# Value projection moved out of the convolution and row-store stages into the split-precision gate GEMM, computed token-major, with its evacuation, stores and buffers

A Trainium2 kernel in raw Bass, reviewed for correctness before it was run.

## The reference

~~~python
import jax, jax.numpy as jnp
from jax import lax
import numpy as np
D_MODEL = 1024
BATCH = 1
SEQ = 1024
DEPTH = 1
DEC_BATCH = 8
DEC_SEQ = 8
PAST_LEN = 4096
PAGE_SIZE = 128
N_MEM = 256
D_CONV = 512
CONV_WIDTH = 31
N_HEADS = 8
HEAD_DIM = 64
D_ATT = N_HEADS * HEAD_DIM
N_IDX_HEADS = 8
IDX_DIM = 64
TOPK_MAX = 256
MEM_HEADS = 4
MEM_HEAD_DIM = 128
D_MEM = MEM_HEADS * MEM_HEAD_DIM
N_BRANCH = 3
D_FF = -(-8 * D_MODEL // (3 * 256)) * 256
Q_BLOCK = 128
EPS = 1e-6
NEG = -1e30
SPLITS = [2 * D_CONV, D_ATT, D_ATT, D_ATT, N_IDX_HEADS * IDX_DIM, IDX_DIM, N_IDX_HEADS, D_MEM, N_BRANCH * D_MODEL]
D_IN = sum(SPLITS)
kernel_name = 'hybrid_conv_dsa_mem_decoder_step'
def rmsnorm(x, g):
    xf = x.astype(jnp.float32)
    y = xf * lax.rsqrt(jnp.mean(xf * xf, axis=-1, keepdims=True) + EPS)
    return (y * g.astype(jnp.float32)).astype(x.dtype)
def layernorm(x, g, b):
    xf = x.astype(jnp.float32)
    mu = jnp.mean(xf, axis=-1, keepdims=True)
    xc = xf - mu
    y = xc * lax.rsqrt(jnp.mean(xc * xc, axis=-1, keepdims=True) + EPS)
    return (y * g.astype(jnp.float32) + b.astype(jnp.float32)).astype(x.dtype)
def branch_inputs(x, g_mix, w_in):
    n, t = x.shape[:2]
    z = rmsnorm(x, g_mix) @ w_in
    offs = np.cumsum(SPLITS)[:-1].tolist()
    glu, q, k, v, qi, ki, wi, qm, gates = jnp.split(z, offs, axis=-1)
    ga, gb = jnp.split(glu, 2, axis=-1)
    u = ga * jax.nn.sigmoid(gb)
    q = q.reshape(n, t, N_HEADS, HEAD_DIM)
    k = k.reshape(n, t, N_HEADS, HEAD_DIM)
    v = v.reshape(n, t, N_HEADS, HEAD_DIM)
    qi = qi.reshape(n, t, N_IDX_HEADS, IDX_DIM)
    qm = qm.reshape(n, t, MEM_HEADS, MEM_HEAD_DIM)
    gates = jax.nn.sigmoid(gates).reshape(n, t, N_BRANCH, D_MODEL)
    return u, q, k, v, qi, ki, wi, qm, gates
def conv_branch(u_ext, w_dw, b_dw, g_ln, b_ln, w_out):
    c = lax.conv_general_dilated(u_ext, w_dw[:, None, :], window_strides=(1,), padding='VALID',
                                 dimension_numbers=('NWC', 'WIO', 'NWC'), feature_group_count=D_CONV)
    c = jax.nn.silu(layernorm(c + b_dw, g_ln, b_ln))
    return c @ w_out
def indexer_scores(qi, wi, ki):
    dots = jnp.einsum('nthd,nld->nthl', qi, ki).astype(jnp.float32) * (IDX_DIM ** -0.5)
    return jnp.einsum('nth,nthl->ntl', wi.astype(jnp.float32) * (N_IDX_HEADS ** -0.5), jax.nn.relu(dots))
def select_keys(scores, qpos, n_sel):
    L = scores.shape[-1]
    causal = jnp.arange(L)[None, None, :] <= qpos[None, :, None]
    _, idx = lax.top_k(jnp.where(causal, scores, NEG), n_sel)
    valid = idx <= qpos[None, :, None]
    return idx, valid
def sparse_attend(q, kg, vg, valid):
    s = jnp.einsum('nthd,ntkhd->nthk', q, kg).astype(jnp.float32) * (HEAD_DIM ** -0.5)
    s = jnp.where(valid[:, :, None, :], s, NEG)
    p = jax.nn.softmax(s, axis=-1).astype(vg.dtype)
    return jnp.einsum('nthk,ntkhd->nthd', p, vg)
_gather_rows = jax.vmap(lambda a, i: a[i])
def dsa_prompt(q, k, v, qi, ki, wi):
    b, s = q.shape[:2]
    n_sel = min(TOPK_MAX, s // 4)
    nb = s // Q_BLOCK
    def blocks(a):
        return jnp.swapaxes(a.reshape((b, nb, Q_BLOCK) + a.shape[2:]), 0, 1)
    def one_block(args):
        qb, qib, wib, bi = args
        qpos = bi * Q_BLOCK + jnp.arange(Q_BLOCK)
        idx, valid = select_keys(indexer_scores(qib, wib, ki), qpos, n_sel)
        return sparse_attend(qb, _gather_rows(k, idx), _gather_rows(v, idx), valid)
    out = lax.map(one_block, (blocks(q), blocks(qi), blocks(wi), jnp.arange(nb)))
    return jnp.swapaxes(out, 0, 1).reshape(q.shape)
def dsa_sample(q, k_new, v_new, qi, ki_new, wi, cache_k, cache_v, cache_idx_k, page_table):
    n, t = q.shape[:2]
    past = page_table.shape[1] * PAGE_SIZE
    n_sel = min(TOPK_MAX, (past + t) // 4)
    ki_past = cache_idx_k[page_table].reshape(n, past, IDX_DIM)
    ki_all = jnp.concatenate([ki_past, ki_new], axis=1)
    qpos = past + jnp.arange(t)
    idx, valid = select_keys(indexer_scores(qi, wi, ki_all), qpos, n_sel)
    in_past = (idx < past)[..., None, None]
    pidx = jnp.minimum(idx, past - 1)
    phys = _gather_rows(page_table, pidx // PAGE_SIZE)
    off = pidx % PAGE_SIZE
    nidx = jnp.clip(idx - past, 0, t - 1)
    kg = jnp.where(in_past, cache_k[phys, off], _gather_rows(k_new, nidx))
    vg = jnp.where(in_past, cache_v[phys, off], _gather_rows(v_new, nidx))
    return sparse_attend(q, kg, vg, valid)
def mem_kv(mem, g, w):
    n, m = mem.shape[:2]
    mk, mv = jnp.split(rmsnorm(mem, g) @ w, 2, axis=-1)
    return mk.reshape(n, m, MEM_HEADS, MEM_HEAD_DIM), mv.reshape(n, m, MEM_HEADS, MEM_HEAD_DIM)
def mem_attend(q, mk, mv):
    s = jnp.einsum('nthd,nmhd->nhtm', q, mk).astype(jnp.float32) * (MEM_HEAD_DIM ** -0.5)
    p = jax.nn.softmax(s, axis=-1).astype(mv.dtype)
    return jnp.einsum('nhtm,nmhd->nthd', p, mv)
def merge_and_ffn(x, oc, oa, om, gates, w_att_out, w_mem_out, w_out, g_ffn, w_ffn_in, w_ffn_out):
    n, t = x.shape[:2]
    oa = oa.reshape(n, t, D_ATT) @ w_att_out
    om = om.reshape(n, t, D_MEM) @ w_mem_out
    m = gates[:, :, 0] * oc + gates[:, :, 1] * oa + gates[:, :, 2] * om
    x = x + m @ w_out
    a, b = jnp.split(rmsnorm(x, g_ffn) @ w_ffn_in, 2, axis=-1)
    return x + (jax.nn.silu(a) * b) @ w_ffn_out
def setup_inputs(seed: int = 0) -> dict:
    key = jax.random.key(seed)
    ks = jax.random.split(key, 32)
    f32 = jnp.float32
    n_pages = PAST_LEN // PAGE_SIZE
    n_used = DEC_BATCH * n_pages
    n_phys = n_used + max(1, n_used // 4)
    def nrm(k, shape, scale=1.0):
        return jax.random.normal(k, shape, f32) * scale
    def gain(k, shape):
        return 1.0 + 0.05 * jax.random.normal(k, shape, f32)
    page_table = jax.random.permutation(ks[0], n_phys)[:n_used].reshape(DEC_BATCH, n_pages).astype(jnp.int32)
    return {
        'x_prompt': nrm(ks[1], (BATCH, SEQ, D_MODEL)),
        'x_sample': nrm(ks[2], (DEC_BATCH, DEC_SEQ, D_MODEL)),
        'mem_prompt': nrm(ks[3], (BATCH, N_MEM, D_MODEL)),
        'cache_conv': nrm(ks[4], (DEPTH, DEC_BATCH, CONV_WIDTH - 1, D_CONV), 0.5),
        'cache_k': nrm(ks[5], (DEPTH, n_phys, PAGE_SIZE, N_HEADS, HEAD_DIM)),
        'cache_v': nrm(ks[6], (DEPTH, n_phys, PAGE_SIZE, N_HEADS, HEAD_DIM)),
        'cache_idx_k': nrm(ks[7], (DEPTH, n_phys, PAGE_SIZE, IDX_DIM)),
        'cache_mem_k': nrm(ks[8], (DEPTH, DEC_BATCH, N_MEM, MEM_HEADS, MEM_HEAD_DIM)),
        'cache_mem_v': nrm(ks[9], (DEPTH, DEC_BATCH, N_MEM, MEM_HEADS, MEM_HEAD_DIM)),
        'page_table': page_table,
        'g_mix': gain(ks[10], (DEPTH, D_MODEL)),
        'w_in': nrm(ks[11], (DEPTH, D_MODEL, D_IN), D_MODEL ** -0.5),
        'w_conv_dw': nrm(ks[12], (DEPTH, CONV_WIDTH, D_CONV), CONV_WIDTH ** -0.5),
        'b_conv_dw': nrm(ks[13], (DEPTH, D_CONV), 0.02),
        'g_conv_ln': gain(ks[14], (DEPTH, D_CONV)),
        'b_conv_ln': nrm(ks[15], (DEPTH, D_CONV), 0.02),
        'w_conv_out': nrm(ks[16], (DEPTH, D_CONV, D_MODEL), D_CONV ** -0.5),
        'w_att_out': nrm(ks[17], (DEPTH, D_ATT, D_MODEL), D_ATT ** -0.5),
        'g_mem': gain(ks[18], (DEPTH, D_MODEL)),
        'w_mem_kv': nrm(ks[19], (DEPTH, D_MODEL, 2 * D_MEM), D_MODEL ** -0.5),
        'w_mem_out': nrm(ks[20], (DEPTH, D_MEM, D_MODEL), D_MEM ** -0.5),
        'w_out': nrm(ks[21], (DEPTH, D_MODEL, D_MODEL), D_MODEL ** -0.5),
        'g_ffn': gain(ks[22], (DEPTH, D_MODEL)),
        'w_ffn_in': nrm(ks[23], (DEPTH, D_MODEL, 2 * D_FF), D_MODEL ** -0.5),
        'w_ffn_out': nrm(ks[24], (DEPTH, D_FF, D_MODEL), D_FF ** -0.5),
        'g_final': gain(ks[25], (D_MODEL,)),
    }
def reference(x_prompt, x_sample, mem_prompt, cache_conv, cache_k, cache_v, cache_idx_k, cache_mem_k, cache_mem_v,
              page_table, g_mix, w_in, w_conv_dw, b_conv_dw, g_conv_ln, b_conv_ln, w_conv_out, w_att_out, g_mem,
              w_mem_kv, w_mem_out, w_out, g_ffn, w_ffn_in, w_ffn_out, g_final):
    xp, xs = x_prompt, x_sample
    b = xp.shape[0]
    conv_p, k_p, v_p, ik_p, mk_p, mv_p = [], [], [], [], [], []
    conv_s, k_s, v_s, ik_s = [], [], [], []
    for l in range(DEPTH):
        u, q, k, v, qi, ki, wi, qm, gates = branch_inputs(xp, g_mix[l], w_in[l])
        u_ext = jnp.concatenate([jnp.zeros((b, CONV_WIDTH - 1, D_CONV), u.dtype), u], axis=1)
        oc = conv_branch(u_ext, w_conv_dw[l], b_conv_dw[l], g_conv_ln[l], b_conv_ln[l], w_conv_out[l])
        oa = dsa_prompt(q, k, v, qi, ki, wi)
        mk, mv = mem_kv(mem_prompt, g_mem[l], w_mem_kv[l])
        om = mem_attend(qm, mk, mv)
        xp = merge_and_ffn(xp, oc, oa, om, gates, w_att_out[l], w_mem_out[l], w_out[l], g_ffn[l], w_ffn_in[l], w_ffn_out[l])
        conv_p.append(u_ext[:, -(CONV_WIDTH - 1):])
        k_p.append(k)
        v_p.append(v)
        ik_p.append(ki)
        mk_p.append(mk)
        mv_p.append(mv)
        u, q, k, v, qi, ki, wi, qm, gates = branch_inputs(xs, g_mix[l], w_in[l])
        u_ext = jnp.concatenate([cache_conv[l].astype(u.dtype), u], axis=1)
        oc = conv_branch(u_ext, w_conv_dw[l], b_conv_dw[l], g_conv_ln[l], b_conv_ln[l], w_conv_out[l])
        oa = dsa_sample(q, k, v, qi, ki, wi, cache_k[l], cache_v[l], cache_idx_k[l], page_table)
        om = mem_attend(qm, cache_mem_k[l], cache_mem_v[l])
        xs = merge_and_ffn(xs, oc, oa, om, gates, w_att_out[l], w_mem_out[l], w_out[l], g_ffn[l], w_ffn_in[l], w_ffn_out[l])
        conv_s.append(u_ext[:, -(CONV_WIDTH - 1):])
        k_s.append(k)
        v_s.append(v)
        ik_s.append(ki)
    y_prompt = rmsnorm(xp, g_final)
    y_sample = rmsnorm(xs, g_final)
    conv_state_prompt = jnp.stack(conv_p)
    k_prompt = jnp.stack(k_p)
    v_prompt = jnp.stack(v_p)
    idx_k_prompt = jnp.stack(ik_p)
    mem_k_prompt = jnp.stack(mk_p)
    mem_v_prompt = jnp.stack(mv_p)
    conv_state_sample = jnp.stack(conv_s)
    k_sample = jnp.stack(k_s)
    v_sample = jnp.stack(v_s)
    idx_k_sample = jnp.stack(ik_s)
    return (y_prompt, y_sample, conv_state_prompt, k_prompt, v_prompt, idx_k_prompt, mem_k_prompt, mem_v_prompt,
            conv_state_sample, k_sample, v_sample, idx_k_sample)
_drawn_inputs = setup_inputs
def setup_inputs(seed=0):
    import zlib
    import numpy as np
    out = dict(_drawn_inputs(seed))
    spreads = {}
    factors = {'b_conv_dw': 4.23, 'g_conv_ln': 2.88, 'b_conv_ln': 7.965}
    for name, (base, spread) in spreads.items():
        noise = np.random.default_rng([zlib.crc32(name.encode()), seed]).standard_normal(out[name].shape)
        drawn = base * np.exp(spread * noise) if base else spread * noise
        out[name] = __import__('jax').numpy.asarray(drawn.astype(out[name].dtype))
    for name, factor in factors.items():
        out[name] = (out[name] * factor).astype(out[name].dtype)
    return out
~~~

## The kernel before

This version passed the check below.

Parts that the change does not touch are left out, as marked.

~~~python
from contextlib import ExitStack, contextmanager
import concourse.bass as bass
from concourse import mybir
F32 = mybir.dt.float32
F32R = mybir.dt.float32r
BF16 = mybir.dt.bfloat16
I32 = mybir.dt.int32
ALU = mybir.AluOpType
ACT = mybir.ActivationFunctionType
AX = mybir.AxisListType.X
P = 128
D = 1024
KD = D // P
NB3 = 3
SEQ = 1024
NSEQ, TDEC = 8, 8
NS = NSEQ * TDEC
NT = SEQ + NS
QB = SEQ // P
PAST, PAGE = 4096, 128
NPAGE = PAST // PAGE
NPHYS = 320
DC, CW = 512, 31
KC = DC // P
HEADS, HD = 8, 64
DA = HEADS * HD
IDXD = 64
MH, MD = 4, 128
NMEM = 256
DFF = 2816
KF = DFF // P
FFN_PARTS = [(0, 6), (6, 6), (12, 6), (18, 4)]
TOPK = 256
EPS = 1e-6
NPARAM = 4 * KD + 3 * KC
NEG = -1e30
SPANS = [(0, 384), (384, 384), (768, 320)]
O_GLU, O_Q, O_K, O_V, O_QI = 0, 1024, 1536, 2048, 2560
O_KI, O_WI, O_QM, O_G = 3072, 3136, 3144, 3656
Z_Q, Z_K, Z_QI, Z_C = 0, 4, 8, 12
ZT_V, ZT_OM = 0, 4
S_OM, S_C = 0, 4
class Memory:
    def __init__(self, nc, io):
        self.nc = nc
        self.x_prompt, self.x_sample, self.mem_prompt, self.cache_conv = (io[n] for n in (
# ... lines 47 to 65 left out
class Link:
    def __init__(self, eng, sem):
        self.eng, self.sem, self.n = eng, sem, 0
    def __call__(self, ins):
# ... lines 70 to 72 left out
class RmsNorm:
    def __init__(self, m, name, src, dst, gain, chunks, spans, sq, rstd, banks, src_ready=None):
        self.m, self.src, self.dst, self.gain, self.chunks, self.spans = m, src, dst, gain, chunks, spans
        self.sq, self.rstd, self.banks, self.src_ready = sq, rstd, banks, src_ready
# ... lines 77 to 113 left out
class SplitRmsNorm(RmsNorm):
    def __init__(self, m, name, src, hi, lo, gain, chunks, spans, sq, rstd, banks):
        RmsNorm.__init__(self, m, name, src, sq, gain, chunks, spans, sq, rstd, banks)
        self.hi, self.lo = hi, lo
        self.hi_done, self.lo_done = m.sem(name + "_hi"), m.sem(name + "_lo")
    def act(self, act):
        RmsNorm.act(self, act)
        for c in range(self.chunks):
            act.wait_ge(self.done, c + 1)
            self.m.nc.scalar.copy(self.hi[:, c, :], self.sq[:, c % 2, 0:self.n]).then_inc(self.hi_done, 1)
    def pool(self, pool):
        for c in range(self.chunks):
# ... lines 126 to 142 left out
                                           scalar=self.gain[:, c:c + 1], in1=self.rstd[:, 0:n],
                                           op0=ALU.mult, op1=ALU.mult).then_inc(self.done, 1)
class Segment:
    def __init__(self, rounds, kc, slab, hi, lo, ready=()):
        self.rounds, self.kc, self.slab, self.hi, self.lo, self.ready = rounds, kc, slab, hi, lo, ready
class SplitGemm:
    def __init__(self, m, ctx, name, segments, kc):
        self.m, self.segments = m, segments
        def sb(n, dt):
            return ctx.enter_context(m.nc.sbuf_tensor(name + n, [P, 2, kc, P], dt))
# ... lines 153 to 158 left out
    def sync(self, sp):
        for g, r0 in zip(self.segments, self.first):
            with rounds(sp, 0, g.rounds) as r:
                for s in range(2):
                    sp.wait_ge(self.lo_done, r * 2 + (2 * r0 + s + 1))
                    sp.dma_start(self.raw[:, s, 0:g.kc, :], g.slab(r, s)).then_inc(self.w_in[s], 16)
    def round_hi(self, act, g, r, r0, s):
        act.wait_ge(self.w_in[s], r * 16 + (r0 + 1) * 16)
        act.wait_ge(self.full[s], r * 3 + (3 * r0 + 3))
        self.m.nc.scalar.copy(self.w_hi[:, s, 0:g.kc, :], self.raw[:, s, 0:g.kc, :]).then_inc(self.hi_done, 1)
    def scalar(self, act, evacs):
        for s in range(2):
# ... lines 171 to 184 left out
    def gpsimd(self, pool):
# ... lines 186 to 188 left out
        for g, r0 in zip(self.segments, self.first):
            with rounds(pool, 0, g.rounds) as r:
                for s in range(2):
                    pool.wait_ge(self.hi_done, r * 2 + (2 * r0 + s + 1))
                    self.m.nc.gpsimd.tensor_tensor(self.w_lo[:, s, 0:g.kc, :], self.raw[:, s, 0:g.kc, :],
                                                   self.w_hi[:, s, 0:g.kc, :], ALU.subtract).then_inc(self.lo_done, 1)
    def tensor(self, pe):
        nc = self.m.nc
        for g, r0 in zip(self.segments, self.first):
            for sem, value in g.ready:
                pe.wait_ge(sem, value)
            with rounds(pe, 0, g.rounds) as r:
                for s in range(2):
                    pe.wait_ge(self.lo_done, r * 2 + (2 * r0 + s + 3))
                    for n, (a, w) in enumerate(SPANS):
                        pe.wait_ge(self.emptied[s], r * 3 + (3 * r0 + n + 1))
                        out = self.m.B[3 * s + n][:, 0:w]
                        for k in range(g.kc):
                            nc.tensor.matmul(out, self.w_hi[:, s, k, :], g.hi[:, k, a:a + w], start=(k == 0), stop=False)
                            nc.tensor.matmul(out, self.w_hi[:, s, k, :], g.lo[:, k, a:a + w], start=False, stop=False)
                            mm = nc.tensor.matmul(out, self.w_lo[:, s, k, :], g.hi[:, k, a:a + w], start=False,
                                                  stop=(k == g.kc - 1))
                        mm.then_inc(self.full[s], 1)
    def wait_full(self, eng, r, s, r0, n):
        eng.wait_ge(self.full[s], r * 3 + (3 * r0 + n + 4))
@contextmanager
def rounds(eng, start, end):
    if end - start == 1:
        yield start
    elif end > start:
        with eng.Fori(start, end) as i:
            yield i
def wcols(w, c0, n):
    return w.rearrange("(k p) n -> p k n", p=P)[:, :, bass.ds(c0, n)]
def stage_constants(nc, m):
# ... lines 224 to 226 left out
    with nc.Block() as block:
# ... lines 228 to 243 left out
        def _(dve):
            dve.wait_ge(s_const, 15)
            nc.vector.tensor_scalar(m.bigident[:, :], m.ident[:, :], -NEG, None, ALU.mult).then_inc(s_const, 1)
            nc.vector.tensor_scalar(m.trib[:, :], m.tri[:, :], 1.0 / -NEG, None, ALU.mult).then_inc(s_const, 1)
            dve.wait_ge(s_turned, 1)
# ... lines 249 to 260 left out
        def _(pe):
            pe.wait_ge(s_const, 15)
            pe.wait_ge(m.gains_in, 16 * 8)
            nc.tensor.transpose(m.B[0][:, 0:NPARAM], m.param_rows[:, :], m.ident[0:NPARAM, 0:NPARAM]).then_inc(s_turned, 1)
def stage_inputs(nc, m):
    with ExitStack() as ctx:
        xin = ctx.enter_context(nc.sbuf_tensor("xin", [P, 3, D], F32))
        sq = ctx.enter_context(nc.sbuf_tensor("x_sq", [P, 2, NT], F32))
        rstd = ctx.enter_context(nc.sbuf_tensor("x_rstd", [P, NT], F32))
# ... lines 270 to 275 left out
        with nc.Block() as block:
            @block.sync
            def _(sp):
                for t, (a, w) in enumerate(tiles):
                    if t >= 3:
                        sp.wait_ge(turned, 2 * (t - 2))
                    src = m.x_prompt[a:a + w, :] if a < SEQ else m.x_sample[:, :]
                    sp.dma_start(xin[0:w, t % 3, :], src).then_inc(x_in[t % 3], 16)
# ... lines 284 to 288 left out
            def _(pe):
                for t, (a, w) in enumerate(tiles):
                    pe.wait_ge(x_in[t % 3], 16 * (t // 3 + 1))
                    for g in range(2):
                        if t >= 2:
                            pe.wait_ge(ev_act if g == 0 else ev_dve, t - 1)
                        bank = m.B[(2 * t + g) % 4]
                        for k in range(4):
                            mm = nc.tensor.transpose(bank[:, k * P:k * P + w],
                                                     xin[0:w, t % 3, (4 * g + k) * P:(4 * g + k + 1) * P],
                                                     m.ident[0:w, 0:w])
                        mm.then_inc(turned, 1)
                norm.pe(pe)
            def evac(eng, copy, g, done):
                for t, (a, w) in enumerate(tiles):
                    eng.wait_ge(turned, 2 * t + g + 1)
                    bank = m.B[(2 * t + g) % 4][:, :].rearrange("p (k n) -> p k n", k=4)[:, :, 0:w]
                    copy(xT[:, 4 * g:4 * g + 4, a:a + w], bank).then_inc(done, 1)
            @block.scalar
            def _(act):
# ... lines 309 to 318 left out
def project(nc, m, name, slab_of, n_iter, dst_chunk, per=4, spans=SPANS, src=None, dst=None):
# ... lines 320 to 326 left out
    with ExitStack() as ctx:
        ring = ctx.enter_context(nc.sbuf_tensor(name + "_ring", [P, per, KD, 2 * P], F32))
        with nc.Block() as block:
            @block.sync
            def _(sp):
                for s in range(per):
                    sp.dma_start(ring[:, s], slab_of(s)).then_inc(w_in[s], 16)
                if n_iter > 1:
                    with rounds(sp, 1, n_iter) as i:
                        for s in range(per):
                            sp.wait_ge(full[1], ((i - 1) * per + s + 1) * ns)
                            sp.dma_start(ring[:, s], slab_of(i * per + s)).then_inc(w_in[s], 16)
            @block.tensor
# ... lines 340 to 370 left out
def stage_memory_kv(nc, m, mkvT, mkv):
    with ExitStack() as ctx:
        memx = ctx.enter_context(nc.sbuf_tensor("memx", [P, 2, D], F32))
        memT = ctx.enter_context(nc.sbuf_tensor("memT", [P, KD, NMEM], F32))
        sq = ctx.enter_context(nc.sbuf_tensor("mem_sq", [P, 2, NMEM], F32))
        rstd = ctx.enter_context(nc.sbuf_tensor("mem_rstd", [P, NMEM], F32))
# ... lines 377 to 427 left out
def stage_memory_attention(nc, m, mkvT, mkv):
# ... lines 429 to 431 left out
    with ExitStack() as ctx:
        ck = ctx.enter_context(nc.sbuf_tensor("memc_k", [P, 2, 2, 512], F32))
        cv = ctx.enter_context(nc.sbuf_tensor("memc_v", [P, 2, 2, 512], F32))
        ckT = ctx.enter_context(nc.sbuf_tensor("memc_kT", [P, 4, NMEM], F32))
        prob = ctx.enter_context(nc.sbuf_tensor("mem_prob", [P, 2, MH, NMEM], F32))
        pT = ctx.enter_context(nc.sbuf_tensor("mem_probT", [P, MH, 2, P], F32))
        top = ctx.enter_context(nc.sbuf_tensor("mem_top", [P, 2, 4], F32))
        total = ctx.enter_context(nc.sbuf_tensor("mem_total", [P, 2, 4], F32))
# ... lines 440 to 554 left out
def stage_conv(nc, m):
    UL = CW - 1
    with ExitStack() as ctx:
        u = ctx.enter_context(nc.sbuf_tensor("u_prompt", [P, KC, UL + SEQ], F32))
        us = ctx.enter_context(nc.sbuf_tensor("u_sample", [P, KC, NSEQ, UL + TDEC], F32))
        wdw = ctx.enter_context(nc.sbuf_tensor("w_dw", [P, KC, CW], F32))
# ... lines 561 to 565 left out
        HR = 4 * UL
        with ExitStack() as ring_ctx:
            wdr = ring_ctx.enter_context(nc.sbuf_tensor("w_dw_rows", [CW, DC], F32))
            hist = ring_ctx.enter_context(nc.sbuf_tensor("conv_hist", [P, 2, DC], F32))
            utok = ring_ctx.enter_context(nc.sbuf_tensor("u_tok", [P, 2, DC], F32))
            sg = ring_ctx.enter_context(nc.sbuf_tensor("sigmoid_b", [P, 3, 384], F32))
            ring = ring_ctx.enter_context(nc.sbuf_tensor("glu_ring", [P, 2, KD, 2, P], F32))
            with nc.Block() as block:
                @block.sync
                def _(sp):
# ... lines 576 to 579 left out
                    for j in range(KC):
                        if j >= 2:
                            sp.wait_ge(s_a, 3 * (j - 1))
                        for ab in range(2):
                            sp.dma_start(ring[:, j % 2, :, ab, :], wcols(m.w_in, O_GLU + ab * DC + j * P, P)
                                         ).then_inc(w_in[j % 2], 16)
                    sp.dma_start(m.o_cs[:, 0:UL - TDEC, :], m.cache_conv[:, TDEC:UL, :]).then_inc(stored, 16)
                    sp.wait_ge(s_te, 5)
                    for s in range(NSEQ):
                        sp.dma_start(m.o_cs[s, UL - TDEC:UL, :], utok[s * TDEC:(s + 1) * TDEC, 1, :]).then_inc(stored, 16)
                    sp.dma_start(m.o_cp[:, :], utok[P - UL:P, 0, :]).then_inc(stored, 16)
                    sp.wait_ge(stored, 16 * (NSEQ + 2))
                @block.tensor
                def _(pe):
# ... lines 594 to 605 left out
                    for j in range(KC):
                        pe.wait_ge(w_in[j % 2], 32 * (j // 2 + 1))
                        for ab in (1, 0):
                            for n, (a, w) in enumerate(SPANS):
                                if j >= 1:
                                    pe.wait_ge(s_sg if ab else s_u, 3 * (j - 1) + n + 1)
                                for k in range(KD):
                                    mm = nc.tensor.matmul(m.B[3 * ab + n][:, 0:w], ring[:, j % 2, k, ab, :],
                                                          m.hT[:, k, a:a + w], start=(k == 0), stop=(k == KD - 1))
                                mm.then_inc(s_b if ab else s_a, 1)
                    pe.wait_ge(s_u, 3 * KC)
                    pe.wait_ge(s_te, 3)
# ... lines 618 to 667 left out
        sq = ctx.enter_context(nc.sbuf_tensor("conv_sq", [P, 2, NT], F32))
        rstd = ctx.enter_context(nc.sbuf_tensor("conv_rstd", [P, NT], F32))
        tap, s_mean, s_cent = m.sem("conv_taps"), m.sem("conv_mean"), m.sem("conv_centered")
        norm = RmsNorm(m, "convnorm", acc, acc, m.gln_sb, KC, SPANS, sq, rstd, m.B[4:7])
        s_silu, om_out = m.sem("conv_silu"), m.sem("om_spilled")
        per = 4
        runs = ((2, O_Q, m.z, Z_Q), (1, O_V, m.zt, ZT_V), (1, O_QI, m.z, Z_QI))
        first = [0, 2, 3, 4]
        pring = ctx.enter_context(nc.sbuf_tensor("qkvi_ring", [P, per, KD, P], F32))
        p_in = [m.sem(f"qkvi_w_in{s}") for s in range(per)]
        full = [m.sem(f"qkvi_full{s}") for s in range(per)]
        emptied = [m.sem(f"qkvi_emptied{s}") for s in range(2)]
        with nc.Block() as block:
            @block.sync
            def _(sp):
                for (nr, col, _, _), r0 in zip(runs, first):
                    with rounds(sp, 0, nr) as r:
                        for s in range(per):
                            sp.wait_ge(full[s], r * 3 + (3 * r0 + 3))
                            sp.dma_start(pring[:, s], wcols(m.w_in, r * (per * P) + (col + s * P), P)
                                         ).then_inc(p_in[s], 16)
            @block.gpsimd
            def _(pool):
                pool.dma_start(m.branch_spill[:, S_OM:S_OM + MH, :], m.zt[:, ZT_OM:ZT_OM + MH, :]).then_inc(om_out, 16)
                pool.wait_ge(om_out, 16)
            @block.vector
# ... lines 694 to 716 left out
            def _(pe):
                for (nr, _, _, _), r0 in zip(runs, first):
                    with rounds(pe, 0, nr) as r:
                        for s in range(per):
                            pe.wait_ge(p_in[s], r * 16 + (r0 + 1) * 16)
                            for n, (a, w) in enumerate(SPANS):
                                pe.wait_ge(emptied[s % 2], r * 6 + (6 * r0 + 3 * (s // 2) + n + 1))
                                for k in range(KD):
                                    mm = nc.tensor.matmul(m.B[3 * (s % 2) + n][:, 0:w], pring[:, s, k, :],
                                                          m.hT[:, k, a:a + w], start=(k == 0), stop=(k == KD - 1))
                                mm.then_inc(full[s], 1)
                for e in emptied:
                    pe.wait_ge(e, 6 * first[-1] + 3)
                pe.wait_ge(tap, 2 * KC * CW)
                for c in range(KC):
# ... lines 732 to 737 left out
            def _(act):
# ... lines 739 to 742 left out
                for (nr, _, home, chunk), r0 in zip(runs, first):
                    with rounds(act, 0, nr) as r:
                        for s in range(per):
                            for n, (a, w) in enumerate(SPANS):
                                act.wait_ge(full[s], r * 3 + (3 * r0 + n + 4))
                                nc.scalar.copy(home[:, bass.ds(r * per + (chunk + s), 1), a:a + w],
                                               m.B[3 * (s % 2) + n][:, 0:w].rearrange("p (a w) -> p a w", a=1)
                                               ).then_inc(emptied[s % 2], 1)
                act.wait_ge(s_cent, 3 * KC)
                norm.act(act)
# ... lines 753 to 757 left out
def stage_rows(nc, m):
    ntile = QB + 1
    tiles = [(t * P, P) for t in range(QB)] + [(SEQ, NS)]
    with ExitStack() as ctx:
        w = ctx.enter_context(nc.sbuf_tensor("w_idx", [P, KD, 2 * IDXD + HEADS], F32))
        krow = ctx.enter_context(nc.sbuf_tensor("k_rows", [P, 2, DA], F32))
        vrow = ctx.enter_context(nc.sbuf_tensor("v_rows", [P, QB, DA], F32))
        k_src, v_src = m.z[:, Z_K:Z_K + 4, :], m.zt[:, ZT_V:ZT_V + 4, :]
        vrows = [vrow[:, t, :] for t in range(QB)] + [m.vsamp[:, :]]
        w_in, s_ki, s_kie = m.sem("idx_w_in"), m.sem("idx_keys"), m.sem("idx_keys_evac")
        s_kw, s_kwe = m.sem("kiw"), m.sem("kiw_evac")
        s_kt, s_kte, s_vt, s_vte = m.sem("k_turned"), m.sem("k_rows_ready"), m.sem("v_turned"), m.sem("v_rows_ready")
        k_out = [m.sem(f"k_rows_out{i}") for i in range(2)]
        stored = m.sem("rows_stored")
        with nc.Block() as block:
            @block.sync
            def _(sp):
                for a in (0, IDXD):
                    sp.dma_start(w[:, :, a:a + IDXD], wcols(m.w_in, O_KI, IDXD)).then_inc(w_in, 16)
                sp.dma_start(w[:, :, 2 * IDXD:], wcols(m.w_in, O_WI, HEADS)).then_inc(w_in, 16)
                sp.dma_start(m.branch_spill[:, S_C:S_C + KC, :], m.z[:, Z_C:Z_C + KC, :]).then_inc(stored, 16)
                for t, (a, n) in enumerate(tiles):
                    sp.wait_ge(s_kte, t + 1)
                    dst = m.o_kp[a:a + n, :] if a < SEQ else m.o_ks[:, :]
                    sp.dma_start(dst, krow[0:n, t % 2, :]).then_inc(k_out[t % 2], 16)
                    sp.wait_ge(s_vte, t + 1)
                    dst = m.o_vp[a:a + n, :] if a < SEQ else m.o_vs[:, :]
                    sp.dma_start(dst, vrows[t][0:n, :]).then_inc(stored, 16)
                    sp.wait_ge(s_kwe, t + 1)
                    dst = m.o_ip[a:a + n, :] if a < SEQ else m.o_is[:, :]
                    sp.dma_start(dst, m.kiw[0:n, t, 0:IDXD]).then_inc(stored, 16)
                sp.wait_ge(k_out[0], 16 * 5)
                sp.wait_ge(k_out[1], 16 * 4)
                sp.wait_ge(stored, 32 * ntile + 16)
            @block.tensor
            def _(pe):
                pe.wait_ge(w_in, 48)
                for n, (a, cw) in enumerate(SPANS):
                    for k in range(KD):
# ... lines 797 to 799 left out
                for t, (a, n) in enumerate(tiles):
# ... lines 801 to 803 left out
                        mm = nc.tensor.matmul(m.B[7][0:n, 0:IDXD + HEADS], m.hT[:, k, a:a + n], w[:, k, IDXD:],
                                              start=(k == 0), stop=(k == KD - 1))
                    mm.then_inc(s_kw, 1)
                    for b, src, turned, emptied in ((3, k_src, s_kt, s_kte), (5, v_src, s_vt, s_vte)):
                        if t >= 2:
                            pe.wait_ge(emptied, t - 1)
                        for c in range(4):
                            mm = nc.tensor.transpose(m.B[b + t % 2][0:n, c * P:(c + 1) * P], src[:, c, a:a + n],
                                                     m.ident[:, :])
                        mm.then_inc(turned, 1)
            @block.scalar
            def _(act):
                for n, (a, cw) in enumerate(SPANS):
                    act.wait_ge(s_ki, n + 1)
                    nc.scalar.copy(m.kiT[:, a:a + cw], m.B[n][:, 0:cw]).then_inc(s_kie, 1)
                for t, (a, n) in enumerate(tiles):
                    act.wait_ge(s_kt, t + 1)
                    if t >= 2:
                        act.wait_ge(k_out[t % 2], 16 * (t // 2))
                    nc.scalar.copy(krow[0:n, t % 2, :], m.B[3 + t % 2][0:n, :]).then_inc(s_kte, 1)
                act.wait_ge(s_kie, 3)
            @block.vector
            def _(dve):
                for t, (a, n) in enumerate(tiles):
                    dve.wait_ge(s_kw, t + 1)
                    nc.vector.tensor_copy(m.kiw[0:n, t, :], m.B[7][0:n, 0:IDXD + HEADS]).then_inc(s_kwe, 1)
                    dve.wait_ge(s_vt, t + 1)
                    nc.vector.tensor_copy(vrows[t][0:n, :], m.B[5 + t % 2][0:n, :]).then_inc(s_vte, 1)
                dve.wait_ge(s_kwe, ntile)
                dve.wait_ge(s_vte, ntile)
                nc.vector.tensor_scalar(m.kiw[:, 0:QB, IDXD:], m.kiw[:, 0:QB, IDXD:], HEADS ** -0.5, None, ALU.mult
                                        ).then_inc(m.wi_scaled, 1)
                nc.vector.tensor_scalar(m.kiw[0:NS, QB, IDXD:], m.kiw[0:NS, QB, IDXD:], HEADS ** -0.5, None, ALU.mult
                                        ).then_inc(m.wi_scaled, 1)
                dve.wait_ge(m.wi_scaled, 2)
MOFF = [P * b * (b + 1) // 2 for b in range(QB + 1)]
FB = TOPK // P
NB = QB - FB
IOFF = [MOFF[b] - MOFF[FB] for b in range(QB + 1)]
BITS = 31
NPAIR = NSEQ // 2
HALF = PAST // 2
SW = HALF + NS
def prompt_scores(m, b):
    return m.z[:, Z_C:Z_C + KC, :].rearrange("p c n -> p (c n)")[:, IOFF[b]:IOFF[b] + P * (b + 1)]
def stage_prompt_scores(nc, m):
    def sl(b):
        return prompt_scores(m, b)
    with ExitStack() as c1:
        steps = [(b, h) for b in range(FB, QB) for h in range(HEADS)]
        s_dots, s_relu, s_acc, s_split = m.sem("pidx_dots"), m.sem("pidx_relu"), m.sem("pidx_acc"), m.sem("h_split")
        with nc.Block() as block:
            relu = c1.enter_context(nc.sbuf_tensor("pidx_relu_out", [P, 2, SEQ], F32))
            @block.gpsimd
            def _(pool):
                for c in range(KD):
                    nc.gpsimd.tensor_copy(m.a_hi[:, c, :], m.hT[:, c, :]).then_inc(s_split, 1)
                    pool.wait_ge(s_split, 2 * c + 1)
                    nc.gpsimd.tensor_tensor(m.a_lo[:, c, :], m.hT[:, c, :], m.a_hi[:, c, :], ALU.subtract
# ... lines 863 to 865 left out
            def _(pe):
                for n, (b, h) in enumerate(steps):
                    L = P * (b + 1)
# ... lines 869 to 878 left out
            def _(act):
                for n, (b, h) in enumerate(steps):
                    L = P * (b + 1)
# ... lines 882 to 887 left out
            def _(dve):
                for n, (b, h) in enumerate(steps):
                    L = P * (b + 1)
# ... lines 891 to 903 left out
def stage_select(nc, m, sscore):
    def sl(b):
        return prompt_scores(m, b)
    with ExitStack() as ctx:
        gate = ctx.enter_context(nc.sbuf_tensor("gate_out", [P, 2, NT], F32))
        gate_out = [m.sem(f"gate_spilled{s}") for s in range(2)]
        gemm = SplitGemm(m, ctx, "gates", [Segment(NB3 * KD // 2, KD, lambda r, s: wcols(m.w_in, r * (2 * P) + (O_G + s * P), P),
                                                   m.a_hi, m.a_lo)], KD)
        with nc.Block() as block:
            NJ = NB + 1
            cnt = ctx.enter_context(nc.sbuf_tensor("sel_count", [P, NJ], F32))
            other = ctx.enter_context(nc.sbuf_tensor("sel_other_half", [P, 1], F32))
            negative = ctx.enter_context(nc.sbuf_tensor("sel_negative", [P, NJ], F32))
            isneg = ctx.enter_context(nc.sbuf_tensor("sel_isneg", [P, NJ], I32))
            bound = ctx.enter_context(nc.sbuf_tensor("sel_bound", [P, NJ], I32))
            cand = ctx.enter_context(nc.sbuf_tensor("sel_cand", [P, NJ], I32))
            bit = ctx.enter_context(nc.sbuf_tensor("sel_bit", [P, NJ], I32))
            keep = ctx.enter_context(nc.sbuf_tensor("sel_keep", [P, NJ], I32))
            need = ctx.enter_context(nc.sbuf_tensor("sel_need", [P, NJ], F32))
            above = ctx.enter_context(nc.sbuf_tensor("sel_above", [P, SW], BF16))
            tied = ctx.enter_context(nc.sbuf_tensor("sel_tied", [P, SW], BF16))
# ... lines 925 to 934 left out
                gemm.tensor(pe)
            @block.scalar
            def _(act):
                def evac(r, s, r0):
                    act.wait_ge(gate_out[s], r * 16 + 16)
                    for n, (a, w) in enumerate(SPANS):
                        gemm.wait_full(act, r, s, r0, n)
                        nc.scalar.activation(gate[:, s, a:a + w], m.B[3 * s + n][:, 0:w], ACT.Sigmoid
                                             ).then_inc(gemm.emptied[s], 1)
                    act.wait_ge(gemm.emptied[s], r * 3 + (3 * r0 + 6))
                    act.dma_start(m.gate_spill[:, bass.ds(r * 2 + s, 1), :], gate[:, s:s + 1, :]
                                  ).then_inc(gate_out[s], 16)
                for s in range(2):
                    act.sem_inc(gate_out[s], 16)
                gemm.scalar(act, [evac])
                for s in range(2):
                    act.wait_ge(gate_out[s], 16 * (NB3 * KD // 2 + 1))
            @block.vector
            def _(dve):
                link = Link(dve, s_set)
# ... lines 955 to 1019 left out
def stage_prompt_attend(nc, m):
# ... lines 1021 to 1023 left out
    with ExitStack() as ctx:
        prob = ctx.enter_context(nc.sbuf_tensor("att_prob", [P, 3, SEQ], F32))
        pT = ctx.enter_context(nc.sbuf_tensor("att_probT", [P, 2, QB, P], F32))
        top = ctx.enter_context(nc.sbuf_tensor("att_top", [P, 2], F32))
        negtop = ctx.enter_context(nc.sbuf_tensor("att_negtop", [P, 2], F32))
        total = ctx.enter_context(nc.sbuf_tensor("att_total", [P, 2, HEADS], F32))
        outn = ctx.enter_context(nc.sbuf_tensor("att_out", [P, DA], F32))
        vtok = ctx.enter_context(nc.sbuf_tensor("att_v", [P, QB, DA], F32))
# ... lines 1032 to 1164 left out
PPC = 4
# ... lines 1166 to 1215 left out
def stage_sample_score(nc, m, score):
    with ExitStack() as ctx:
        page = ctx.enter_context(nc.sbuf_tensor("ik_page", [P, 2, PPC, 2, IDXD], F32))
        kT = ctx.enter_context(nc.sbuf_tensor("ik_T", [P, 2, 512], F32))
        relu = ctx.enter_context(nc.sbuf_tensor("ik_relu", [P, 2, 512], F32))
# ... lines 1221 to 1225 left out
        NQ = 2 * NPAIR
# ... lines 1227 to 1318 left out
def stage_sample_attend(nc, m):
    scale = HD ** -0.5
    NCH = 2 * NC2
    S = [m.z[:, Z_K + c, 0:512] for c in range(NCH + 1)]
    SS = m.z[:, Z_K:Z_K + NCH, 0:512]
    KT = [m.z[:, Z_K + 4 * par:Z_K + 4 * par + 4, 512:SEQ] for par in range(2)]
    VP = [m.z[:, Z_K + 9, 0:512], m.z[:, Z_K + 10, 0:512], m.z[:, Z_K + 11, 0:512], m.z[:, Z_K + 8, 512:SEQ]]
    PT = [m.z[:, Z_K + 9, 512:SEQ], m.z[:, Z_K + 10, 512:SEQ]]
    NKP = 8
    with ExitStack() as ctx:
        kp = ctx.enter_context(nc.sbuf_tensor("k_page", [P, NKP, DA], F32))
        outn = ctx.enter_context(nc.sbuf_tensor("satt_out", [P, DA], F32))
        top = ctx.enter_context(nc.sbuf_tensor("satt_top", [P, NCH + 1], F32))
        negtop = ctx.enter_context(nc.sbuf_tensor("satt_negtop", [P, 2], F32))
        total = ctx.enter_context(nc.sbuf_tensor("satt_total", [P, 2], F32))
# ... lines 1334 to 1341 left out
        NG = 16
# ... lines 1343 to 1533 left out
def stage_merge(nc, m):
    branches = ((m.w_conv_out, m.z_back[:, S_C:S_C + KC, :]), (m.w_att_out, m.z[:, Z_Q:Z_Q + 4, :]),
                (m.w_mem_out, m.z_back[:, S_OM:S_OM + MH, :]))
    U = 2 * NB3
    NR = KD // 2
    with ExitStack() as ctx:
        ring = ctx.enter_context(nc.sbuf_tensor("merge_ring", [P, U, 4, P], F32))
        gate = ctx.enter_context(nc.sbuf_tensor("merge_gate", [P, 2, NT], F32))
        total = ctx.enter_context(nc.sbuf_tensor("merge_total", [P, 1, NT], F32))
# ... lines 1543 to 1643 left out
def stage_ffn_norm(nc, m):
    with ExitStack() as ctx:
        sq = ctx.enter_context(nc.sbuf_tensor("ffnnorm_sq", [P, 2, NT], F32))
        rstd = ctx.enter_context(nc.sbuf_tensor("ffnnorm_rstd", [P, NT], F32))
# ... lines 1648 to 1661 left out
def stage_ffn(nc, m):
    with ExitStack() as ctx:
        width = max(n for _, n in FFN_PARTS)
        f_hi = ctx.enter_context(nc.sbuf_tensor("ffn_f_hi", [P, width, NT], F32R))
        f_lo = ctx.enter_context(nc.sbuf_tensor("ffn_f_lo", [P, width, NT], F32R))
        silu = ctx.enter_context(nc.sbuf_tensor("ffn_silu", [P, NT], F32))
        full_f = ctx.enter_context(nc.sbuf_tensor("ffn_f", [P, NT], F32))
# ... lines 1669 to 1678 left out
        with nc.Block() as block:
# ... lines 1680 to 1689 left out
            def _(act):
                def evac_a(r, s, r0):
                    if s == 0:
                        act.wait_ge(gemm.emptied[1], r * 3 + (3 * r0 + 3))
                        for n, (a, w) in enumerate(SPANS):
                            gemm.wait_full(act, r, s, r0, n)
                            nc.scalar.activation(silu[:, a:a + w], m.B[n][:, 0:w], ACT.Silu
                                                 ).then_inc(gemm.emptied[0], 1)
                gemm.scalar(act, [evac_a, None] * len(FFN_PARTS))
            @block.vector
            def _(dve):
                for p, (j0, nj) in enumerate(FFN_PARTS):
                    r0 = gemm.first[2 * p]
                    with dve.Fori(0, nj) as r:
                        for n, (a, w) in enumerate(SPANS):
                            gemm.wait_full(dve, r, 1, r0, n)
                            dve.wait_ge(gemm.emptied[0], r * 3 + (3 * r0 + n + 4))
                            nc.vector.tensor_tensor(full_f[:, a:a + w], m.B[3 + n][:, 0:w], silu[:, a:a + w], ALU.mult
                                                    ).then_inc(gemm.emptied[1], 1)
                        dve.wait_ge(gemm.emptied[1], r * 3 + (3 * r0 + 6))
                        f = full_f[:, :].rearrange("p (a n) -> p a n", a=1)
                        hi = f_hi[:, bass.ds(r, 1), :]
                        nc.vector.tensor_copy(hi, f).then_inc(chain, 1)
                        dve.wait_ge(chain, r * 2 + (2 * j0 + 1))
                        nc.vector.tensor_tensor(f_lo[:, bass.ds(r, 1), :], f, hi, ALU.subtract).then_inc(chain, 1)
                        dve.wait_ge(chain, r * 2 + (2 * j0 + 2))
                    add_to_x2(nc, m, gemm, dve, KD // 2, gemm.first[2 * p + 1])
                for s in range(2):
                    dve.wait_ge(gemm.emptied[s], 3 * gemm.first[-1] + 3)
def stage_output(nc, m):
    tiles = [(t * P, P) for t in range(QB)] + [(SEQ, NS)]
    with ExitStack() as ctx:
        sq = ctx.enter_context(nc.sbuf_tensor("finnorm_sq", [P, 2, NT], F32))
        rstd = ctx.enter_context(nc.sbuf_tensor("finnorm_rstd", [P, NT], F32))
        norm = RmsNorm(m, "finnorm", m.x2, m.x2, m.g_fin_sb, KD, SPANS, sq, rstd, m.B[4:7])
        y = ctx.enter_context(nc.sbuf_tensor("y_rows", [P, 3, D], F32))
        turned, ev = m.sem("y_turned"), [m.sem("y_evac_act"), m.sem("y_evac_dve")]
        stored = [m.sem(f"y_stored{i}") for i in range(3)]
        with nc.Block() as block:
            @block.tensor
            def _(pe):
                norm.pe(pe)
                pe.wait_ge(norm.done, KD)
                for t, (a, w) in enumerate(tiles):
                    for g in range(2):
                        if t >= 2:
                            pe.wait_ge(ev[g], t - 1)
                        for k in range(4):
                            mm = nc.tensor.transpose(m.B[2 * (t % 2) + g][0:w, k * P:(k + 1) * P],
                                                     m.x2[:, 4 * g + k, a:a + w], m.ident[:, :])
                        mm.then_inc(turned, 1)
            def evac(eng, copy, g):
                for t, (a, w) in enumerate(tiles):
                    eng.wait_ge(turned, 2 * t + g + 1)
                    if t >= 3:
                        eng.wait_ge(stored[t % 3], 16 * (t // 3))
                    copy(y[0:w, t % 3, g * 512:(g + 1) * 512], m.B[2 * (t % 2) + g][0:w, :]).then_inc(ev[g], 1)
            @block.scalar
            def _(act):
# ... lines 1749 to 1755 left out
            def _(sp):
                for t, (a, w) in enumerate(tiles):
                    for e in ev:
                        sp.wait_ge(e, t + 1)
                    dst = m.o_yp[a:a + w, :] if a < SEQ else m.o_ys[:, :]
                    sp.dma_start(dst, y[0:w, t % 3, :]).then_inc(stored[t % 3], 16)
                for i in range(3):
                    sp.wait_ge(stored[i], 16 * 3)
def build(nc, io):
    with ExitStack() as ctx:
        m = Memory(nc, io)
        in_phase = []
        def sem(name):
            in_phase.append(nc.alloc_semaphore(name))
# ... lines 1770 to 1776 left out
        def sb(name, shape, dt=F32, c=ctx, side="left"):
            return c.enter_context(nc.sbuf_tensor(name, shape, dt, side=side))
        m.BB = ctx.enter_context(nc.psum_tensor("banks", [P, 8 * 512], F32))
# ... lines 1780 to 1788 left out
        m.x_spilled = ctx.enter_context(nc.semaphore("x_spilled"))
        c_z, c_zt, c_ki, c_h = (ctx.enter_context(ExitStack()) for _ in range(4))
        m.z = sb("z", [P, 16, NT], c=c_z, side="right")
        m.zt = sb("zt", [P, 8, NT], c=c_zt, side="right")
        m.kiT = sb("kiT", [P, NT], c=c_ki)
        m.kiw = sb("kiw", [P, QB + 1, IDXD + HEADS], c=c_ki)
        m.vsamp = sb("vsamp", [NS, DA], c=c_ki)
# ... lines 1796 to 1849 left out
def kernel(**inputs):
# ... lines 1851 to 1872 left out
    for name, shape in shapes.items():
        a = _np.ascontiguousarray(inputs[name]).reshape(shape)
        arrays["in_" + name] = a
        io[name] = nc.dram_tensor("in_" + name, shape, I32 if name == "page_table" else F32, kind="ExternalInput").ap()
    for name, (shape, _) in outs.items():
        io[name] = nc.dram_tensor("out_" + name, shape, F32, kind="ExternalOutput").ap()
    io["x_spill"] = nc.dram_tensor("x_spill_dram", (P, KD, NT), F32, kind="Internal").ap()
    io["branch_spill"] = nc.dram_tensor("branch_spill_dram", (P, 8, NT), F32, kind="Internal").ap()
    io["gate_spill"] = nc.dram_tensor("gate_spill_dram", (P, NB3 * KD, NT), F32, kind="Internal").ap()
# ... lines 1882 to 1885 left out
~~~

## The change

The value projection no longer runs as a full fp32 GEMM whose feature-major result must then be transposed into token rows. It becomes a first segment of the hi/lo split GEMM that already computes the gates during key selection, with the activations as the stationary operand so that rows of V come out directly. ScalarE evacuates whole banks, stores the prompt rows to DRAM and keeps the sample rows in `vsamp`. The transposes, the `vrow` buffer and four chunks of `zt` go away.

~~~diff
--- before.py
+++ after.py
@@ -34,12 +34,13 @@
 EPS = 1e-6
 NPARAM = 4 * KD + 3 * KC
 NEG = -1e30
 SPANS = [(0, 384), (384, 384), (768, 320)]
+TILE_SPANS = [[t * P for t in range(4)], [t * P for t in range(4, QB)], [NT - P]]
 O_GLU, O_Q, O_K, O_V, O_QI = 0, 1024, 1536, 2048, 2560
 O_KI, O_WI, O_QM, O_G = 3072, 3136, 3144, 3656
 Z_Q, Z_K, Z_QI, Z_C = 0, 4, 8, 12
-ZT_V, ZT_OM = 0, 4
+ZT_OM = 0
 S_OM, S_C = 0, 4
 class Memory:
     def __init__(self, nc, io):
         self.nc = nc
@@ -142,10 +143,11 @@
             nc.vector.scalar_tensor_tensor(out=self.sq[:, c % 2, 0:n], in0=self.src[:, c, 0:n],
                                            scalar=self.gain[:, c:c + 1], in1=self.rstd[:, 0:n],
                                            op0=ALU.mult, op1=ALU.mult).then_inc(self.done, 1)
 class Segment:
-    def __init__(self, rounds, kc, slab, hi, lo, ready=()):
+    def __init__(self, rounds, kc, slab, hi, lo, ready=(), token_major=False):
         self.rounds, self.kc, self.slab, self.hi, self.lo, self.ready = rounds, kc, slab, hi, lo, ready
+        self.token_major = token_major
 class SplitGemm:
     def __init__(self, m, ctx, name, segments, kc):
         self.m, self.segments = m, segments
         def sb(n, dt):
@@ -202,14 +204,27 @@
                     pe.wait_ge(self.lo_done, r * 2 + (2 * r0 + s + 3))
                     for n, (a, w) in enumerate(SPANS):
                         pe.wait_ge(self.emptied[s], r * 3 + (3 * r0 + n + 1))
                         out = self.m.B[3 * s + n][:, 0:w]
+                        if g.token_major:
+                            self.token_tiles(g, s, n).then_inc(self.full[s], 1)
+                            continue
                         for k in range(g.kc):
                             nc.tensor.matmul(out, self.w_hi[:, s, k, :], g.hi[:, k, a:a + w], start=(k == 0), stop=False)
                             nc.tensor.matmul(out, self.w_hi[:, s, k, :], g.lo[:, k, a:a + w], start=False, stop=False)
                             mm = nc.tensor.matmul(out, self.w_lo[:, s, k, :], g.hi[:, k, a:a + w], start=False,
                                                   stop=(k == g.kc - 1))
                         mm.then_inc(self.full[s], 1)
+    def token_tiles(self, g, s, n):
+        nc = self.m.nc
+        for i, a in enumerate(TILE_SPANS[n]):
+            out = self.m.B[3 * s + n][:, i * P:(i + 1) * P]
+            for k in range(g.kc):
+                nc.tensor.matmul(out, g.hi[:, k, a:a + P], self.w_hi[:, s, k, :], start=(k == 0), stop=False)
+                nc.tensor.matmul(out, g.hi[:, k, a:a + P], self.w_lo[:, s, k, :], start=False, stop=False)
+                mm = nc.tensor.matmul(out, g.lo[:, k, a:a + P], self.w_hi[:, s, k, :], start=False,
+                                      stop=(k == g.kc - 1))
+        return mm
     def wait_full(self, eng, r, s, r0, n):
         eng.wait_ge(self.full[s], r * 3 + (3 * r0 + n + 4))
 @contextmanager
 def rounds(eng, start, end):
@@ -670,10 +685,10 @@
         tap, s_mean, s_cent = m.sem("conv_taps"), m.sem("conv_mean"), m.sem("conv_centered")
         norm = RmsNorm(m, "convnorm", acc, acc, m.gln_sb, KC, SPANS, sq, rstd, m.B[4:7])
         s_silu, om_out = m.sem("conv_silu"), m.sem("om_spilled")
         per = 4
-        runs = ((2, O_Q, m.z, Z_Q), (1, O_V, m.zt, ZT_V), (1, O_QI, m.z, Z_QI))
-        first = [0, 2, 3, 4]
+        runs = ((2, O_Q, m.z, Z_Q), (1, O_QI, m.z, Z_QI))
+        first = [0, 2, 3]
         pring = ctx.enter_context(nc.sbuf_tensor("qkvi_ring", [P, per, KD, P], F32))
         p_in = [m.sem(f"qkvi_w_in{s}") for s in range(per)]
         full = [m.sem(f"qkvi_full{s}") for s in range(per)]
         emptied = [m.sem(f"qkvi_emptied{s}") for s in range(2)]
@@ -760,14 +775,11 @@
     tiles = [(t * P, P) for t in range(QB)] + [(SEQ, NS)]
     with ExitStack() as ctx:
         w = ctx.enter_context(nc.sbuf_tensor("w_idx", [P, KD, 2 * IDXD + HEADS], F32))
         krow = ctx.enter_context(nc.sbuf_tensor("k_rows", [P, 2, DA], F32))
-        vrow = ctx.enter_context(nc.sbuf_tensor("v_rows", [P, QB, DA], F32))
-        k_src, v_src = m.z[:, Z_K:Z_K + 4, :], m.zt[:, ZT_V:ZT_V + 4, :]
-        vrows = [vrow[:, t, :] for t in range(QB)] + [m.vsamp[:, :]]
         w_in, s_ki, s_kie = m.sem("idx_w_in"), m.sem("idx_keys"), m.sem("idx_keys_evac")
         s_kw, s_kwe = m.sem("kiw"), m.sem("kiw_evac")
-        s_kt, s_kte, s_vt, s_vte = m.sem("k_turned"), m.sem("k_rows_ready"), m.sem("v_turned"), m.sem("v_rows_ready")
+        s_kt, s_kte = m.sem("k_turned"), m.sem("k_rows_ready")
         k_out = [m.sem(f"k_rows_out{i}") for i in range(2)]
         stored = m.sem("rows_stored")
         with nc.Block() as block:
             @block.sync
@@ -779,17 +791,14 @@
                 for t, (a, n) in enumerate(tiles):
                     sp.wait_ge(s_kte, t + 1)
                     dst = m.o_kp[a:a + n, :] if a < SEQ else m.o_ks[:, :]
                     sp.dma_start(dst, krow[0:n, t % 2, :]).then_inc(k_out[t % 2], 16)
-                    sp.wait_ge(s_vte, t + 1)
-                    dst = m.o_vp[a:a + n, :] if a < SEQ else m.o_vs[:, :]
-                    sp.dma_start(dst, vrows[t][0:n, :]).then_inc(stored, 16)
                     sp.wait_ge(s_kwe, t + 1)
                     dst = m.o_ip[a:a + n, :] if a < SEQ else m.o_is[:, :]
                     sp.dma_start(dst, m.kiw[0:n, t, 0:IDXD]).then_inc(stored, 16)
                 sp.wait_ge(k_out[0], 16 * 5)
                 sp.wait_ge(k_out[1], 16 * 4)
-                sp.wait_ge(stored, 32 * ntile + 16)
+                sp.wait_ge(stored, 16 * ntile + 16)
             @block.tensor
             def _(pe):
                 pe.wait_ge(w_in, 48)
                 for n, (a, cw) in enumerate(SPANS):
@@ -803,15 +812,14 @@
                     for k in range(KD):
                         mm = nc.tensor.matmul(m.B[7][0:n, 0:IDXD + HEADS], m.hT[:, k, a:a + n], w[:, k, IDXD:],
                                               start=(k == 0), stop=(k == KD - 1))
                     mm.then_inc(s_kw, 1)
-                    for b, src, turned, emptied in ((3, k_src, s_kt, s_kte), (5, v_src, s_vt, s_vte)):
-                        if t >= 2:
-                            pe.wait_ge(emptied, t - 1)
-                        for c in range(4):
-                            mm = nc.tensor.transpose(m.B[b + t % 2][0:n, c * P:(c + 1) * P], src[:, c, a:a + n],
-                                                     m.ident[:, :])
-                        mm.then_inc(turned, 1)
+                    if t >= 2:
+                        pe.wait_ge(s_kte, t - 1)
+                    for c in range(4):
+                        mm = nc.tensor.transpose(m.B[3 + t % 2][0:n, c * P:(c + 1) * P], m.z[:, Z_K + c, a:a + n],
+                                                 m.ident[:, :])
+                    mm.then_inc(s_kt, 1)
             @block.scalar
             def _(act):
                 for n, (a, cw) in enumerate(SPANS):
                     act.wait_ge(s_ki, n + 1)
@@ -826,12 +834,9 @@
             def _(dve):
                 for t, (a, n) in enumerate(tiles):
                     dve.wait_ge(s_kw, t + 1)
                     nc.vector.tensor_copy(m.kiw[0:n, t, :], m.B[7][0:n, 0:IDXD + HEADS]).then_inc(s_kwe, 1)
-                    dve.wait_ge(s_vt, t + 1)
-                    nc.vector.tensor_copy(vrows[t][0:n, :], m.B[5 + t % 2][0:n, :]).then_inc(s_vte, 1)
                 dve.wait_ge(s_kwe, ntile)
-                dve.wait_ge(s_vte, ntile)
                 nc.vector.tensor_scalar(m.kiw[:, 0:QB, IDXD:], m.kiw[:, 0:QB, IDXD:], HEADS ** -0.5, None, ALU.mult
                                         ).then_inc(m.wi_scaled, 1)
                 nc.vector.tensor_scalar(m.kiw[0:NS, QB, IDXD:], m.kiw[0:NS, QB, IDXD:], HEADS ** -0.5, None, ALU.mult
                                         ).then_inc(m.wi_scaled, 1)
@@ -906,9 +911,12 @@
         return prompt_scores(m, b)
     with ExitStack() as ctx:
         gate = ctx.enter_context(nc.sbuf_tensor("gate_out", [P, 2, NT], F32))
         gate_out = [m.sem(f"gate_spilled{s}") for s in range(2)]
-        gemm = SplitGemm(m, ctx, "gates", [Segment(NB3 * KD // 2, KD, lambda r, s: wcols(m.w_in, r * (2 * P) + (O_G + s * P), P),
+        vs_out = m.sem("v_sample_stored")
+        gemm = SplitGemm(m, ctx, "gates", [Segment(DA // (2 * P), KD, lambda r, s: wcols(m.w_in, r * (2 * P) + (O_V + s * P), P),
+                                                   m.a_hi, m.a_lo, token_major=True),
+                                           Segment(NB3 * KD // 2, KD, lambda r, s: wcols(m.w_in, r * (2 * P) + (O_G + s * P), P),
                                                    m.a_hi, m.a_lo)], KD)
         with nc.Block() as block:
             NJ = NB + 1
             cnt = ctx.enter_context(nc.sbuf_tensor("sel_count", [P, NJ], F32))
@@ -934,10 +942,21 @@
             def _(pe):
                 gemm.tensor(pe)
             @block.scalar
             def _(act):
-                def evac(r, s, r0):
-                    act.wait_ge(gate_out[s], r * 16 + 16)
+                def evac_values(r, s, r0):
+                    act.wait_ge(gate_out[s], r * 16 + (r0 + 1) * 16)
+                    for n in range(2):
+                        gemm.wait_full(act, r, s, r0, n)
+                        nc.scalar.copy(gate[:, s, n * 512:(n + 1) * 512], m.B[3 * s + n][:, :]).then_inc(gemm.emptied[s], 1)
+                    gemm.wait_full(act, r, s, r0, 2)
+                    nc.scalar.copy(m.vsamp[:, bass.ds(r * (2 * P) + s * P, P)], m.B[3 * s + 2][NS:P, 0:P]
+                                   ).then_inc(gemm.emptied[s], 1)
+                    act.wait_ge(gemm.emptied[s], r * 3 + (3 * r0 + 6))
+                    act.dma_start(m.o_vp.rearrange("(t p) n -> p t n", p=P)[:, :, bass.ds(r * (2 * P) + s * P, P)],
+                                  gate[:, s, 0:SEQ].rearrange("p (t n) -> p t n", n=P)).then_inc(gate_out[s], 16)
+                def evac_gates(r, s, r0):
+                    act.wait_ge(gate_out[s], r * 16 + (r0 + 1) * 16)
                     for n, (a, w) in enumerate(SPANS):
                         gemm.wait_full(act, r, s, r0, n)
                         nc.scalar.activation(gate[:, s, a:a + w], m.B[3 * s + n][:, 0:w], ACT.Sigmoid
                                              ).then_inc(gemm.emptied[s], 1)
@@ -945,11 +964,13 @@
                     act.dma_start(m.gate_spill[:, bass.ds(r * 2 + s, 1), :], gate[:, s:s + 1, :]
                                   ).then_inc(gate_out[s], 16)
                 for s in range(2):
                     act.sem_inc(gate_out[s], 16)
-                gemm.scalar(act, [evac])
+                gemm.scalar(act, [evac_values, evac_gates])
+                act.dma_start(m.o_vs[:, :], m.vsamp[:, :]).then_inc(vs_out, 16)
                 for s in range(2):
-                    act.wait_ge(gate_out[s], 16 * (NB3 * KD // 2 + 1))
+                    act.wait_ge(gate_out[s], 16 * (gemm.first[-1] + 1))
+                act.wait_ge(vs_out, 16)
             @block.vector
             def _(dve):
                 link = Link(dve, s_set)
                 for b in range(FB):
@@ -1788,9 +1809,9 @@
         m.wcol, m.wpick = sb("wcol", [P, NPAIR]), sb("wpick", [P, NPAIR, HEADS])
         m.x_spilled = ctx.enter_context(nc.semaphore("x_spilled"))
         c_z, c_zt, c_ki, c_h = (ctx.enter_context(ExitStack()) for _ in range(4))
         m.z = sb("z", [P, 16, NT], c=c_z, side="right")
-        m.zt = sb("zt", [P, 8, NT], c=c_zt, side="right")
+        m.zt = sb("zt", [P, 4, NT], c=c_zt, side="right")
         m.kiT = sb("kiT", [P, NT], c=c_ki)
         m.kiw = sb("kiw", [P, QB + 1, IDXD + HEADS], c=c_ki)
         m.vsamp = sb("vsamp", [NS, DA], c=c_ki)
         m.hT = sb("hT", [P, KD, NT], c=c_h)
~~~

## The check

The check is the build for the chip, then a run in the instruction-level simulator with its race detector on. The run must end, and the outputs must be finite and agree with the reference within bounds. The ways it can end:

A. it passes
B. a data race: two accesses to the same memory (SBUF, PSUM or DRAM) that nothing orders, a PSUM bank conflict among them
C. a semaphore race: a wait that different increments can meet, or an increment or clear that is not ordered with a wait and can change what the wait sees
D. deadlock or hang: instructions wait on each other for ever, whether the build finds the cycle, the simulator stops, or the run times out
E. NaN or inf turns up in an output or on the way
F. wrong values: finite, but they differ from the reference by more than the check allows
G. a read of memory that was never written or still holds another tile's data, or an access out of bounds
H. the build refuses the kernel: no space, an operand or instruction that the hardware rules do not allow, or a check of the builder such as low-precision accumulation
I. the chip stops the program with an error

## The review, before the run

**Token tiles and layout.** `TILE_SPANS` is [0,128,256,384], [512,640,768,896], [960].
- Banks 0 and 1 of a slot hold eight 128-token tiles. `gate[p, s, t*128+j]` is therefore V[t*128+p, r*256+s*128+j], which is what the rearranged `m.o_vp` store expects.
- The last tile covers tokens 960..1087, so sample tokens sit in PSUM partitions 64..127. The copy reads `[NS:P, 0:P]`, 64 rows starting at 64, into `vsamp` partitions 0..63. Both starts are quadrant-aligned, and there is one input.
- Weight columns run from `O_V` = 2048 over 2 rounds × 2 slots × 128 = 512. The largest `vsamp` slice ends at 256+128+128 = 512.

**PSUM accumulation.** Four groups share a bank, and each starts with `start=(k == 0)`. The Trainium skill's PSUM page says such a start clears written bits over the whole bank but leaves the data. Each tile finishes all eight k steps before the next starts, so no open partial sum is lost. Every one of the 512 columns read is written. In bank 2 only columns 0:128 are written, and only those are read.

**Bank reuse.** PE waits `emptied[s] >= r*3 + 3*r0 + n + 1`. The waits imply a starting value of 3. `evac_values` increments once per bank in order 0, 1, 2, so the three per round match the gate segment. `full[s]` still rises three per round, because `token_tiles` returns the last matmul of each bank.

**gate buffer.** `gate_out[s]` starts at 16.
- Value rounds wait for 16 and 32. Gate round 0 has r0 = 2 and waits for 48 = 16 + 2·16, so the value stores have left `gate` before sigmoid overwrites it.
- The total is 16·(1+2+12) = 240. The final wait is 16·(`gemm.first[-1]`+1), which is 240 if `first` ends with the total of 14. The FFN's `3 * gemm.first[-1] + 3` uses it that way.
- One DMA per semaphore is in flight at a time.

**Copies before stores.** `act.wait_ge(gemm.emptied[s], r*3 + (3*r0 + 6))` precedes each prompt store. It also covers the `vsamp` copy of that slot. The `o_vs` DMA follows all of them and is waited through `vs_out`.

**Consumers.** Prompt attention allocates `att_v` in its own later stage, and sample attention comes after selection. ACT waits for both stores before its block ends. No visible stage reads `vsamp` or `o_vp` earlier.

**Conv stage.** `first = [0, 2, 3]`; the final PE wait is 6·3+3 = 21 = 3 + 3 rounds × 6. `zip` ignores the trailing total.

**Row stage.** `stored` gets 16 + 9·16 = 160, equal to `16 * ntile + 16`. `k_out` counts are unchanged at 5 and 4. K transposes still alternate banks 3 and 4 behind `s_kte >= t - 1`, and banks 5 and 6 fall idle. The kiw scaling still waits for all nine copies.

**Space and names.** `zt` shrinks to four chunks and `ZT_OM` becomes 0. The om writer is in omitted code but the spill uses the name. Both visible `ZT_V` uses are gone. SBUF use only falls.

**Operands and numerics.** `a_hi`/`a_lo` are filled for all NT columns in an earlier stage. Swapping operand roles keeps the same pairs, hi·hi, hi·lo and lo·hi. Only lo·lo is dropped, as in the gates and FFN. V does not influence key selection, so a small rounding difference cannot flip an index.

**Segment hand-over.** The omitted `SplitGemm.scalar` already takes a list of evacuators across segments in the FFN. Two rounds is the shortest segment visible here; a peel of one round leaves one, which `rounds` handles. Two consecutive segments that both evacuate on ACT is a combination the FFN does not show.

**Least trust.** The omitted body of `gemm.scalar` at the value-to-gate boundary, followed by omitted uses of `zt` that might assume eight chunks. The visible counts give neither a reason to fail.

Chances: A 0.86, B 0.03, C 0.01, D 0.02, E 0.005, F 0.025, G 0.015, H 0.03, I 0.005.

Forecast: A

## The result

The version passed the check.

## Which parts matter

Each of these was run through the same check:

- the change without its part at lines 938 to 1792 (from `def evac(r, s, r0):`) of the kernel before: was refused by the build ("IndexError: list index out of range /   line 1835, in build: stage_select(nc, m, sscore) /   line 944, in stage_select: @block.scalar")

## Why

The version passed, so the token-major segment, its evacuation and its counts hold together in the simulator. The one run with a part left out settles a single point. With the part from `def evac(r, s, r0):` left out, the build stopped in `stage_select` with "IndexError: list index out of range" in its `@block.scalar` body. `gemm.scalar` therefore needs one evacuator for each segment, and `[evac_values, evac_gates]` supplies the second. That run never reached the simulator, so it says nothing about the waits or the new `zt` size, which that part also contains.

**Groups in one PSUM bank.** `token_tiles` puts four 128-column groups into banks 0 and 1 of a slot. The k loop is inside the tile loop, so each group ends before the next one's `start=(k == 0)`. The Trainium skill's page on PSUM says such a start clears the written bits over the whole bank and leaves the data, so finished columns survive. With k outside the tiles, a later start would have cleared an open group's bits, and that group's next matmul would have overwritten its partial sum (not run).

**PE against ScalarE.** PE waits on `emptied[s]` before each bank, and ACT waits through `wait_full`. `self.token_tiles(g, s, n).then_inc(self.full[s], 1)` raises `full` once for each bank. `evac_values` raises `emptied` three times a round in the same bank order. An increment for each 128-token tile would have given nine a round instead of three, and ACT could have read a bank too early (not run).

**The shared `gate` buffer.** Both evacuators wait for `r * 16 + (r0 + 1) * 16`. With r0 = 2, the first gate round waits for 48: the seed of 16 plus two value stores. Had `evac_gates` kept `r * 16 + 16`, its first wait would have been for 16, which the seed already meets, and the sigmoid could have overwritten `gate` under a value store (not run).

**Copies before stores.** `act.wait_ge(gemm.emptied[s], r * 3 + (3 * r0 + 6))` stands between the three copies and the `o_vp` store. It includes the `vsamp` copy, so the later `o_vs` store is ordered too.

**The last tile.** `[NT - P]` is 960, so the stationary slice ends exactly at `NT` = 1088 and the sample tokens land in rows 64 to 127. `m.B[3 * s + 2][NS:P, 0:P]` selects those 64 rows. A tile that began at `SEQ` would have run to 1152, past the end of its chunk (not run).

**End of the stage.** The final wait is `16 * (gemm.first[-1] + 1)`. With 2 + 12 rounds, and if `first` ends with the total (the code that sets it is left out above), this is 240, the seed plus 14 stores on each slot. The old expression would have stopped at 208 and left stores unwaited (not run).

**Removed work.** `stored` in `stage_rows` now collects 16 + 9 × 16 = 160, equal to `16 * ntile + 16`. The old `32 * ntile + 16` would have waited for increments that no longer come (not run). In `stage_conv`, `first = [0, 2, 3]` makes the closing PE wait 21, which is 3 plus three rounds of 6.

The evidence does not isolate these orderings one by one. The bodies of `gemm.scalar`, the memory attention's use of `zt` and the later readers of `vsamp` and `o_vp` are left out above, so for them the support is the pass of the whole kernel and, for the list that `gemm.scalar` takes, the build error above.

## On a chip

The pass shows ordering and values in the simulator, not on a chip. Keeping finished columns when a neighbouring group starts in the same bank rests on the PSUM skill page, which reports it as measured on trn2. Nothing shown settles the precision of the hi/lo products with swapped operand roles on a chip.

## The review in hindsight

The forecast was right. The deciding steps were the counts with real numbers: "Gate round 0 has r0 = 2 and waits for 48", the final total of 240, and the note that each tile finishes its eight k steps before the next starts in the same bank.

The hand-over between segments was named as the place of least trust and was argued from the FFN's list of evacuators. The build error in the run with a part left out agrees with that reading: a one-entry list fails for two segments.

One argument was thin. "Prompt attention allocates `att_v` in its own later stage" shows only where a buffer is allocated, not what loads it. The order of the later readers of V was inferred from the position of the stages, and only the pass supports it.

## What to carry to other kernels

When a segment is put in front of an existing one in a shared pipeline, recount every wait with the new round offset, including the waits that protect a shared staging buffer and the final drain. Check that each per-segment list has grown too; here a list one entry short stopped the build. When several accumulation groups that each begin with a start share a PSUM bank and a quadrant, finish each group before starting the next, because a start clears the written bits of the whole bank, in the quadrants it writes, but not the data.
